# Two-layer encoder with three attention groups and two feed-forward blocks per layer

A Trainium2 kernel in raw Bass, and a series of changes to it. Each change is traced through the code, then its result is given.

Each of the two layers runs a feed-forward block, input projections, attention over 68 items, an output projection and a second feed-forward block, with one instruction stream per engine ordered by counting semaphores. In `items`, TensorE computes scores, transposes probabilities three iterations later and multiplies them with the values four iterations later; VectorE takes the maxima and the reciprocals of the sums, and ScalarE takes the exponentials and their sums. Every item belongs to a group: its head outputs collect in the PSUM bank `O_BANK`, ScalarE copies the finished group to `xg_hi`, and VectorE stores the remainder in `xg_lo` and raises `o_set`. Further products listed in `EXTRA` (latent queries, values and keys, then half of the output projection) are issued between the items. The function `nth` turns a count within a layer into the running count for which a wait asks.

## The inputs

The reference program's inputs, by name, type and shape:

~~~text
x_prompt: float32 [1, 512, 1024]
x_sample: float32 [1, 32, 1024]
cache_a_k: float32 [2, 1, 128, 4, 64]
cache_a_v: float32 [2, 1, 128, 4, 64]
cache_b_ckv: float32 [2, 1, 128, 256]
cache_b_krope: float32 [2, 1, 128, 32]
cache_c_k: float32 [2, 1, 128, 2, 64]
cache_c_v: float32 [2, 1, 128, 2, 64]
ffn1_norm: float32 [2, 1024]
ffn1_w_gu: float32 [2, 1024, 5632]
ffn1_w_down: float32 [2, 2816, 1024]
mix_norm: float32 [2, 1024]
w_in: float32 [2, 1024, 1952]
a_rel_bias: float32 [2, 257, 4]
b_q_norm: float32 [2, 384]
b_kv_norm: float32 [2, 256]
b_w_uq: float32 [2, 384, 8, 96]
b_w_uk: float32 [2, 256, 8, 64]
b_w_uv: float32 [2, 256, 8, 64]
c_sinks: float32 [2, 4]
t5_bias: float32 [32, 4]
w_out: float32 [2, 1024, 1024]
ffn2_norm: float32 [2, 1024]
ffn2_w_gu: float32 [2, 1024, 5632]
ffn2_w_down: float32 [2, 2816, 1024]
final_norm: float32 [1024]
~~~

## The kernel

This version passes the check below. Parts that the changes do not touch are left out, as marked.

~~~python
import math
from contextlib import ExitStack
import numpy as np
import concourse.bass as bass
from concourse import mybir
DEPTH, D, F = 2, 1024, 2816
SEQ, SAMPLE, PAST = 512, 32, 128
T = SEQ + SAMPLE
TK = T + PAST
HALF = T // 2
KHALF = TK // 2
P = 128
KD = D // P
NH = F // P
CHUNK = 64
CONSTS = 3 * P + CHUNK
HD = 64
AH, BH, CH, CKV = 4, 8, 4, 2
NOPE, ROPE = 64, 32
RQ, RKV = 384, 256
KQ, KKV = RQ // P, RKV // P
CLIP = 128
EPS = 1e-6
NEG = -1e30
MLA_SCALE = (NOPE + ROPE) ** -0.5
QK_SCALE = HD ** -0.5
UP_CHUNKS = 2 * NH
DOWN_SPLIT = (8, 7, 7)
DOWN_CHUNKS = KD * len(DOWN_SPLIT)
WIN_CHUNKS = 16
OUT_CHUNKS = KD
UP1 = 0
DOWN1 = UP1 + UP_CHUNKS
WIN = DOWN1 + DOWN_CHUNKS
WOUT = WIN + WIN_CHUNKS
UP2 = WOUT + OUT_CHUNKS
DOWN2 = UP2 + UP_CHUNKS
CHUNKS = DOWN2 + DOWN_CHUNKS
J_UP1, J_DOWN1 = 0, UP_CHUNKS
J_WIN = J_DOWN1 + KD
J_OUT = J_WIN + WIN_CHUNKS
J_UP2 = J_OUT + KD
J_DOWN2 = J_UP2 + UP_CHUNKS
JOBS = J_DOWN2 + KD
RAW, SPLIT, PAIRS, LEAD = 2, 4, 4, 3
STREAM = DEPTH * CHUNKS + LEAD
assert (STREAM - 1) % RAW == 0 and CHUNKS % SPLIT == 0 and JOBS % PAIRS == 0 and UP_CHUNKS % 4 == 0
W_CQ, W_CKV, W_KR, W_AV, W_CV, W_AK, W_AQ, W_CQC, W_CK = 0, 3, 5, 6, 8, 9, 11, 13, 15
G_MIX, G_FFN2, G_NEXT, G_Q, G_KV, GAINS = 0, KD, 2 * KD, 3 * KD, 3 * KD + KQ, 3 * KD + KQ + KKV
A_W, C_W = 4 * P, 2 * P + 1
S_W = SAMPLE + PAST
BIAS_A, BIAS_C = 0, AH * A_W
BIAS_SA = BIAS_C + CH * C_W
BIAS_SC = BIAS_SA + S_W
BIAS_W = BIAS_SC + S_W + 1
UQ_TILES = BH
M_UQ, M_UV, M_UK = 0, KQ * UQ_TILES * P, KQ * UQ_TILES * P + KKV * BH * HD
MLA_W = M_UK + KKV * 4 * P
QT = SEQ // P
ITEMS_AC = [(t, g, h) for t in range(QT) for g in "AC" for h in range(4)] + [(QT, g, 0) for g in "AC"]
ITEMS_B = [(t, "B", h) for t in range(QT) for h in range(BH)] + [(QT, "B", h) for h in (0, 4)]
ITEMS = ITEMS_AC + ITEMS_B
NI = len(ITEMS)
FIRST_B = len(ITEMS_AC)
GROUPS = 2 * (QT + 1)
S_RING, T_RING, P_RING = 3, 2, 3
TR_LAG, PV_LAG = 3, 4
LAGS = PV_LAG
assert S_RING == TR_LAG and (NI - 1) % S_RING < 2
def item_group(n):
    t, g, _ = ITEMS[n]
    return t + (QT + 1) * (g == "B")
def group_end(n):
    return item_group(n) if n + 1 == NI or item_group(n + 1) != item_group(n) else None
def place_in_group(n):
    return n - min(m for m in range(NI) if item_group(m) == item_group(n))
def by_vector(n):
    return n % 2 == 0 or ITEMS[n][0] == QT
def copies(n, vector):
    return sum(1 for i in range(n + 1) if by_vector(i) == vector)
WIN_FIRST = 8
WIN_PREPS = [("kv_sum", 0), ("q_sum", 0), ("key_rope", 0)] + [("value_rows", i) for i in range(QT + 1)]
WIN_SLOTS = [("job", c) for c in range(WIN_FIRST)]
for _i, _prep in enumerate(WIN_PREPS):
    WIN_SLOTS += [("job", WIN_FIRST + _i), _prep]
PREPS = len(WIN_SLOTS) - WIN_CHUNKS
assert len(WIN_SLOTS) % PAIRS == 0 and PREPS == QT + 4
def preps_until(slot):
    return sum(1 for kind, _ in WIN_SLOTS[:slot + 1] if kind != "job")
EXTRA_B = ([("uq", h, half) for h in range(BH) for half in range(2)] + [("uv", i, 0) for i in range(QT + 2)]
           + [("uk", k, half) for k in range(BH // 2) for half in range(2)])
EXTRA_OUT = [("out", m, half) for m in range(KD) for half in range(2)]
EXTRA = EXTRA_B + EXTRA_OUT
FIRST_OUT = len(EXTRA_B)
PER_CHUNK = 4
AT_END = 4
EXTRA_AT = (list(range(1, 1 + FIRST_OUT)) + list(range(FIRST_B + PV_LAG + 1, FIRST_B + PV_LAG + 1 + len(EXTRA_OUT) - AT_END))
            + list(range(NI, NI + AT_END)))
EXTRA_OF = {n: e for e, n in enumerate(EXTRA_AT)}
assert len(EXTRA_AT) == len(EXTRA)
def ends_chunk(e):
    return e >= FIRST_OUT and (e - FIRST_OUT) % PER_CHUNK == PER_CHUNK - 1
def extras_signalled(e):
    return sum(1 for i in range(e + 1) if not ends_chunk(i))
def extra_by_vector(e):
    return EXTRA[e][0] in ("uq", "out")
def extras_read(e, vector):
    return sum(1 for i in range(e + 1) if extra_by_vector(i) == vector)
def key_range(n):
    t, g, _ = ITEMS[n]
    first = max(0, t - 1) if g == "C" else 0
    return first * P, (t + 1 - first) * P
def score_width(n):
    t, g, _ = ITEMS[n]
    return (S_W if t == QT else key_range(n)[1]) + (g == "C")
def key_tiles(n):
    return 2 if ITEMS[n][0] == QT else key_range(n)[1] // P
def encoder_program(nc, x_in, w_stream, w_mla, gains_in, first_gain, tables_in, bias_in, consts_in,
                    ckv_cache_t, kr_cache_t, ak_cache_t, ck_cache_t, v_cache, rolls, outs):
    f32, f32r = mybir.dt.float32, mybir.dt.float32r
    ALU, ACT, AX = mybir.AluOpType, mybir.ActivationFunctionType, mybir.AxisListType.X
    y_out, ak_out, av_out, ckv_out, kr_out, ck_out, cv_out = outs
    with ExitStack() as ctx:
        def sb(name, shape, dt=f32, stack=ctx):
            return stack.enter_context(nc.sbuf_tensor(name, shape, dt))
        def sem(name):
            return ctx.enter_context(nc.semaphore(name))
# ... lines 128 to 179 left out
        def qb(h, columns):
            part, tile = divmod(h, BH // 2)
            return q_place[:, part, KD // 2 + tile, columns]
        banks = ctx.enter_context(nc.psum_tensor("banks", [P, 8, 512], f32))
        def pair(j, width=HALF):
            q = j % PAIRS
            return banks[:, 2 * q:2 * q + 2, 0:width]
        def halves(ap):
            return ap.rearrange("p (a b) -> p a b", a=2)
        S_BANKS, T_BANKS, O_BANK, X_BANKS = (0, 1, 2), (4, 5), 6, (3, 7)
        def extra_bank(e):
            return X_BANKS[e % 2]
# ... lines 192 to 231 left out
        LATE_Y = (5, 6, 7)
        NORMS = 3
        SPLIT_AFTER_HI = {1: 0, 3: 1}
        EARLY = 5
        TABLES = 7 * 16
        PL = {output_done: KD // 2, lo_split: CHUNKS, hi_split: CHUNKS, chunk_used: CHUNKS, result_read: JOBS, xg_hi_set: 3 * KD,
# ... lines 238 to 247 left out
        INIT = {lo_split: RAW, chunk_used: SPLIT, result_read: PAIRS, xg_hi_set: KD, xg_set: KD,
                sq_one: EARLY - 1, sq_sum: EARLY + 1}
        def nth(s, l, k):
            return l * PL[s] + (k + INIT.get(s, 0))
        def alone(eng):
            eng.wait_ge(const_loaded, 16)
# ... lines 254 to 271 left out
        def _(act):
            def split_hi(l, c, i=0):
                w = chunk_width(c)
                act.wait_ge(raw_loaded[c % RAW], l * (16 * CHUNKS // RAW) + (i * (4 // RAW * 16) + (c // RAW + 1) * 16))
                act.wait_ge(chunk_used, nth(chunk_used, l, i * 4 + (c + 1 - SPLIT)))
                nc.scalar.activation(w_hi[c % SPLIT][:, 0:w], raw[c % RAW][:, 0:w], ACT.Copy).then_inc(hi_split, 1)
            def root(l, k):
                act.wait_ge(norm_summed, nth(norm_summed, l, k + 1))
                nc.scalar.activation(halves(rstd[:, :]), pair(3), ACT.Sqrt, bias=epsb[:, 0:1], scale=1.0 / D).then_inc(rms_set, 1)
            def gained_hi(l, m, job, column):
                act.wait_ge(result_read, nth(result_read, l, job + m + 1))
                nc.scalar.activation(xg_hi[:, m, :], x[:, m, :], ACT.Copy, scale=column).then_inc(xg_hi_set, 1)
            def up_steps(l, which, c0, i):
                for s in range(4):
# ... lines 286 to 290 left out
            def up_last(l, which, c0):
                for s in range(UP_CHUNKS - 4, UP_CHUNKS):
                    split_hi(l, c0 + s + LEAD)
                    if s % 2 == 0:
                        act.wait_ge(result_read, nth(result_read, l, (J_UP2 if which else J_UP1) + s + 1))
                        nc.scalar.activation(gate[:, :], gate[:, :], ACT.Silu).then_inc(gate_silu, 1)
            def ffn(l, which):
                c_up, c_down = (UP2, DOWN2) if which else (UP1, DOWN1)
                root(l, N_UP2 if which else N_UP1)
                with act.Fori(0, NH // 2 - 1) as i:
                    up_steps(l, which, c_up, i)
                up_last(l, which, c_up)
                if not which:
                    act.wait_ge(gains_loaded, nth(gains_loaded, l, 16))
                for c in range(DOWN_CHUNKS):
                    split_hi(l, c_down + c + LEAD)
                    if c % 3 == 2:
                        m = c // 3
                        g = (G_NEXT if which else G_MIX) + m
                        gained_hi(l, m, J_DOWN2 if which else J_DOWN1, gains[:, g:g + 1])
            def prep_result(l, slot):
# ... lines 312 to 318 left out
                elif kind == "key_rope":
                    nc.scalar.activation(halves(kr[:, 0:T]), pair(slot), ACT.Copy).then_inc(prep_act, 1)
                else:
                    nc.scalar.activation(vac[0:rows, k, :], banks[0:rows, 2 * (slot % PAIRS), 0:3 * P], ACT.Copy).then_inc(prep_act, 1)
            def extra_result(l, e):
                kind, k, half = EXTRA[e]
                if EXTRA[e] == ("uv", 0, 0):
                    act.wait_ge(values_stored, nth(values_stored, l, 32))
                act.wait_ge(extra_done, nth(extra_done, l, e + 1))
                rows = SAMPLE if k == QT else P
                if kind == "uv":
                    nc.scalar.activation(vb[0:rows, k, :], banks[0:rows, extra_bank(e), :], ACT.Copy).then_inc(extra_act, 1)
                else:
                    for i in range(2):
                        done = nc.scalar.activation(kb[0:NOPE, 2 * k + i, half * KHALF:(half + 1) * KHALF],
                                                    banks[NOPE * i:NOPE * (i + 1), extra_bank(e), 0:KHALF], ACT.Copy)
                    done.then_inc(extra_act, 1)
            def items(l):
                for n in range(NI + LAGS):
                    m = n - TR_LAG
                    if 0 <= m < NI and not by_vector(m):
                        act.wait_ge(transposed, nth(transposed, l, m + 1))
                        if m >= P_RING:
                            act.wait_ge(head_done, nth(head_done, l, m - P_RING + 1))
                        k = key_tiles(m)
                        nc.scalar.activation(pts[m % P_RING][:, 0:k, :],
                                             banks[:, T_BANKS[m % T_RING], 0:k * P].rearrange("p (a b) -> p a b", b=P),
                                             ACT.Copy).then_inc(copied_act, 1)
                    if n < NI:
                        w = score_width(n)
                        act.wait_ge(max_set, nth(max_set, l, n + 1))
                        if n >= P_RING:
                            act.wait_ge(transposed, nth(transposed, l, n - P_RING + 1))
                        nc.scalar.activation(probs[n % P_RING][:, 0:w], banks[:, S_BANKS[n % S_RING], 0:w], ACT.Exp,
                                             bias=nmx[:, n:n + 1], accum_out=rs[:, n:n + 1]).then_inc(probs_set, 1)
                    if n in EXTRA_OF:
                        e = EXTRA_OF[n]
                        if not extra_by_vector(e):
                            extra_result(l, e)
                        elif ends_chunk(e):
                            split_hi(l, WOUT + SPLIT + (e - FIRST_OUT) // PER_CHUNK)
                    m = n - PV_LAG
                    if 0 <= m < NI and group_end(m) is not None:
                        g = group_end(m)
                        act.wait_ge(head_done, nth(head_done, l, m + 1))
                        part, bank = output_places(g, xg_hi, banks[:, O_BANK, :])
                        nc.scalar.activation(part, bank, ACT.Copy).then_inc(o_hi_set, 1)
            act.dma_start(gain0[:, :], first_gain).then_inc(gain_loaded, 16)
            for k in range(0, KD, 2):
                act.dma_start(x[:, k, :], x_in[:, k, :]).then_inc(x_loaded[k], 16)
            act.dma_start(consts[:, :], consts_in).then_inc(const_loaded, 16)
            split_hi(0, 0)
            act.wait_ge(gain_loaded, 16)
            for m in range(KD):
                act.wait_ge(x_loaded[m], 16)
                nc.scalar.activation(xg_hi[:, m, :], x[:, m, :], ACT.Copy, scale=gain0[:, m:m + 1]).then_inc(xg_hi_set, 1)
                if m == KD - 3:
                    split_hi(0, 1)
            split_hi(0, 2)
            for dst, old in rolls:
                act.dma_start(dst, old).then_inc(rolled, 16)
            act.wait_ge(const_loaded, 16)
            act.wait_ge(eps_set, 1)
            with act.Fori(0, DEPTH) as l:
# ... lines 383 to 389 left out
                act.dma_start(ckv[:, :, T:TK], ckv_cache_t[l]).then_inc(tables_loaded, 16)
                act.dma_start(kr[:, T:TK], kr_cache_t[l]).then_inc(tables_loaded, 16)
                act.dma_start(ak[:, :, T:TK], ak_cache_t[l]).then_inc(tables_loaded, 16)
                act.dma_start(ck[:, T:TK], ck_cache_t[l]).then_inc(tables_loaded, 16)
# ... lines 394 to 396 left out
                for slot, (kind, c) in enumerate(WIN_SLOTS):
                    if kind != "job":
                        prep_result(l, slot)
                        if kind == "key_rope":
                            act.wait_ge(prep_act, nth(prep_act, l, preps_until(slot)))
                            act.dma_start(kr_out[l], kr[0:ROPE, 0:T]).then_inc(stores, 16)
                        continue
                    split_hi(l, WIN + c + LEAD)
                    if W_CQ < c <= W_CQ + KQ:
                        m = c - 1 - W_CQ
                        act.wait_ge(zsq_sum, nth(zsq_sum, l, m + 1))
                        nc.scalar.activation(zq[:, m, :], zq[:, m, :], ACT.Copy, scale=gains[:, G_Q + m:G_Q + m + 1]).then_inc(zq_gained, 1)
                    if c == W_AQ:
                        act.wait_ge(result_read, nth(result_read, l, J_WIN + c))
# ... lines 411 to 431 left out
            for m in LATE_Y:
                nc.scalar.activation(x[:, m, :], x[:, m, :], ACT.Copy, scale=gains[:, G_NEXT + m:G_NEXT + m + 1]).then_inc(y_gained, 1)
            act.wait_ge(norm_summed, DEPTH * NORMS + 1)
            nc.scalar.activation(halves(rstd[:, :]), pair(0), ACT.Sqrt, bias=epsb[:, 0:1], scale=1.0 / D).then_inc(rms_set, 1)
# ... lines 436 to 458 left out
                def norm(k, job):
                    pool.wait_ge(norm_summed, nth(norm_summed, l, k + 1))
                    for m in range(KD):
                        pool.wait_ge(result_read, nth(result_read, l, job + m + 1))
                        square_and_add(x[:, m, :], sqacc[:, :], (sq_one, nth(sq_one, l, k * (KD - 1) + m)),
                                       (sq_sum, nth(sq_sum, l, k * KD + m)), m == 0)
# ... lines 465 to 485 left out
        def _(dve):
            def split_lo(l, c, i=0):
                w = chunk_width(c)
                dve.wait_ge(hi_split, nth(hi_split, l, i * 4 + (c + 1)))
                nc.vector.scalar_tensor_tensor(w_lo[c % SPLIT][:, 0:w], raw[c % RAW][:, 0:w], 1.0,
                                               w_hi[c % SPLIT][:, 0:w].bitcast(f32), ALU.mult, ALU.subtract).then_inc(lo_split, 1)
            def gained_lo(m, column):
                nc.vector.scalar_tensor_tensor(xg_lo[:, m, :], x[:, m, :], column, xg_hi[:, m, :].bitcast(f32),
                                               ALU.mult, ALU.subtract).then_inc(xg_set, 1)
            def reciprocal_root(l, k):
                dve.wait_ge(rms_set, nth(rms_set, l, k + 1))
                nc.vector.reciprocal(rstd[:, :], rstd[:, :]).then_inc(rstd_set, 1)
                alone(dve)
                dve.wait_ge(rstd_set, nth(rstd_set, l, k + 1))
# ... lines 500 to 512 left out
            def up_as(tile):
                return up[:, :] if len(tile.shape) == 2 else up[:, :].unsqueeze(1)
            def ffn(l, which):
                c_up, c_down = (UP2, DOWN2) if which else (UP1, DOWN1)
                j_down = J_DOWN2 if which else J_DOWN1
                reciprocal_root(l, N_UP2 if which else N_UP1)
                with dve.Fori(0, NH // 2 - 1) as i:
                    for s in range(4):
                        split_lo(l, c_up + s + LEAD, i)
                        dve.wait_ge(chunk_used, nth(chunk_used, l, i * 4 + (c_up + s + 1)))
                        tile = bass.ds(i * 2 + s // 2, 1)
                        hidden_step(l, which, s, i, h_hi[:, tile, :], h_lo[:, tile, :])
                for s in range(UP_CHUNKS - 4, UP_CHUNKS):
                    split_lo(l, c_up + s + LEAD)
                    dve.wait_ge(chunk_used, nth(chunk_used, l, c_up + s + 1))
                    hidden_step(l, which, s, 0, h_hi[:, s // 2, :], h_lo[:, s // 2, :])
                for c in range(DOWN_CHUNKS):
                    split_lo(l, c_down + c + LEAD)
                    if c % 3 == 2:
                        m = c // 3
                        dve.wait_ge(chunk_used, nth(chunk_used, l, c_down + c + 1))
                        nc.vector.scalar_tensor_tensor(halves(x[:, m, :]), pair(m), 0.5, halves(x[:, m, :]), ALU.mult, ALU.add).then_inc(result_read, 1)
                        dve.wait_ge(result_read, nth(result_read, l, j_down + m + 1))
                        dve.wait_ge(xg_hi_set, nth(xg_hi_set, l, (N_UP2 if which else N_UP1) * KD + m + 1))
                        g = (G_NEXT if which else G_MIX) + m
                        gained_lo(m, gains[:, g:g + 1])
            def output_gained_lo(l, m):
                dve.wait_ge(result_read, nth(result_read, l, J_OUT + m + 1))
                dve.wait_ge(xg_hi_set, nth(xg_hi_set, l, N_WIN * KD + m + 1))
                gained_lo(m, gains[:, G_FFN2 + m:G_FFN2 + m + 1])
            def extra_result(l, e):
                kind, k, half = EXTRA[e]
                columns = slice(half * HALF, (half + 1) * HALF)
                if ends_chunk(e):
                    dve.wait_ge(chunk_used, nth(chunk_used, l, WOUT + (e - FIRST_OUT) // PER_CHUNK + 1))
                else:
                    dve.wait_ge(extra_done, nth(extra_done, l, extras_signalled(e)))
                if kind == "uq":
                    nc.vector.tensor_tensor(qb(k, columns), banks[:, extra_bank(e), 0:HALF], tab[:, columns], ALU.mult).then_inc(extra_dve, 1)
                else:
                    nc.vector.scalar_tensor_tensor(x[:, k, columns], banks[:, extra_bank(e), 0:HALF], 1.0, x[:, k, columns],
                                                   ALU.mult, ALU.add).then_inc(extra_dve, 1)
            def items(l):
                for n in range(NI + LAGS):
                    if n < NI:
                        t, g, h = ITEMS[n]
                        w = score_width(n)
                        scores = banks[:, S_BANKS[n % S_RING], 0:w]
                        dve.wait_ge(scored, nth(scored, l, n + 1))
                        if g == "A":
                            b = BIAS_SA if t == QT else BIAS_A + h * A_W + A_W - w
                            nc.vector.tensor_tensor(scores, scores, bias[:, b:b + w], ALU.add).then_inc(biased, 1)
                            dve.wait_ge(biased, nth(biased, l, 1 + sum(1 for i in range(n) if ITEMS[i][1] == "A")))
                        nc.vector.tensor_reduce(nmx[:, n:n + 1], scores, AX, ALU.max, negate=True).then_inc(max_set, 1)
                    m = n - 1
                    if 0 <= m < NI:
                        dve.wait_ge(probs_set, nth(probs_set, l, m + 1))
                        nc.vector.reciprocal(rinv[:, m:m + 1], rs[:, m:m + 1]).then_inc(sum_inv, 1)
                    m = n - TR_LAG
                    if 0 <= m < NI and by_vector(m):
                        dve.wait_ge(transposed, nth(transposed, l, m + 1))
                        if m >= P_RING:
                            dve.wait_ge(head_done, nth(head_done, l, m - P_RING + 1))
                        bank = banks[:, T_BANKS[m % T_RING], :]
                        if ITEMS[m][0] == QT:
                            nc.vector.tensor_copy(pts[m % P_RING][0:SAMPLE, 0, :], bank[0:SAMPLE, 0:P])
                            nc.vector.tensor_copy(pts[m % P_RING][:, 1, :], bank[:, P:2 * P]).then_inc(copied_dve, 1)
                        else:
                            k = key_tiles(m)
                            nc.vector.tensor_copy(pts[m % P_RING][:, 0:k, :], bank[:, 0:k * P].rearrange("p (a b) -> p a b", b=P)).then_inc(copied_dve, 1)
                    h = n - (FIRST_B - BH - 2)
                    if 0 <= h < BH:
                        if h == 0:
                            dve.wait_ge(extra_done, nth(extra_done, l, EXTRA.index(("uk", 0, 0))))
                        nc.vector.tensor_copy(kb[NOPE:P, h, :], kr[NOPE:P, :]).then_inc(keys_set, 1)
                    if n in EXTRA_OF and extra_by_vector(EXTRA_OF[n]):
                        e = EXTRA_OF[n]
                        extra_result(l, e)
                        if ends_chunk(e):
                            split_lo(l, WOUT + SPLIT + (e - FIRST_OUT) // PER_CHUNK)
                    m = n - PV_LAG
                    if 0 <= m < NI and group_end(m) is not None:
                        g = group_end(m)
                        dve.wait_ge(o_hi_set, nth(o_hi_set, l, g + 1))
                        part, bank = output_places(g, xg_lo, banks[:, O_BANK, :])
                        hi_part, _ = output_places(g, xg_hi, banks[:, O_BANK, :])
                        nc.vector.tensor_tensor(part, bank, hi_part.bitcast(f32), ALU.subtract).then_inc(o_set, 1)
            nc.vector.memset(epsb[:, :], EPS).then_inc(eps_set, 1)
            dve.sem_inc(lo_split, RAW)
            dve.sem_inc(result_read, PAIRS)
            split_lo(0, 0)
            for m in range(KD):
                dve.wait_ge(xg_hi_set, m + 1)
                gained_lo(m, gain0[:, m:m + 1])
                if m == KD - 2:
                    split_lo(0, 1)
            for m in range(EARLY, KD):
                place = gate if m == EARLY else up
                if m > EARLY + 1:
                    dve.wait_ge(late_sq, 2 * (m - EARLY) - 1)
                nc.vector.tensor_tensor(place[:, :], x[:, m, :], x[:, m, :], ALU.mult).then_inc(late_sq, 1)
                if m > EARLY:
                    dve.wait_ge(late_sq, 2 * (m - EARLY))
                    nc.vector.tensor_tensor(gate[:, :], gate[:, :], up[:, :], ALU.add).then_inc(late_sq, 1)
            split_lo(0, 2)
            with dve.Fori(0, DEPTH) as l:
                ffn(l, 0)
                reciprocal_root(l, N_WIN)
                for slot, (kind, c) in enumerate(WIN_SLOTS):
# ... lines 622 to 628 left out
                    if kind == "key_rope":
                        dve.wait_ge(prep_act, nth(prep_act, l, preps_until(WIN_SLOTS.index(("q_sum", 0)))))
                        nc.vector.reciprocal(up[:, :], up[:, :]).then_inc(latent_rstd, 1)
                        dve.wait_ge(latent_rstd, nth(latent_rstd, l, 2))
# ... lines 633 to 639 left out
                    if c in range(W_AQ, W_AQ + 2) or c in range(W_CQC, W_CQC + 2):
                        place = aq[:, c - W_AQ, :] if c < W_CQC else cq[:, c - W_CQC, :]
                        nc.vector.scalar_tensor_tensor(halves(place), pair(slot), QK_SCALE, halves(rstd[:, :]), ALU.mult, ALU.mult).then_inc(result_read, 1)
                        continue
                    place = (zq[:, c - W_CQ, :] if c < W_CKV else ckv[:, c - W_CKV, 0:T] if c < W_KR else kr[:, 0:T] if c < W_AV
                             else vt[:, c - W_AV, :] if c < W_AK else ak[:, c - W_AK, 0:T] if c < W_AQ else ck[:, 0:T])
                    nc.vector.tensor_tensor(halves(place), pair(slot), halves(rstd[:, :]), ALU.mult).then_inc(result_read, 1)
                    if c == W_KR:
                        dve.wait_ge(tables_loaded, nth(tables_loaded, l, TABLES))
                        dve.wait_ge(result_read, nth(result_read, l, J_WIN + c + 1))
                        nc.vector.scalar_tensor_tensor(kr[:, 0:T], kr[:, 0:T], 1.0, tab[:, :], ALU.mult, ALU.mult).then_inc(rope_part, 1)
                split_lo(l, WOUT + LEAD)
                items(l)
# ... lines 653 to 673 left out
        def _(pe):
# ... lines 675 to 693 left out
            def sum_of(acc, job):
                for half in range(2):
                    done = mm(banks[:, 2 * (job % PAIRS) + half, 0:HALF], ones, acc[:, half * HALF:(half + 1) * HALF], start=True, stop=True)
                return done
# ... lines 698 to 711 left out
            def ffn(l, which):
                c_up, c_down, j_up, j_down = (UP2, DOWN2, J_UP2, J_DOWN2) if which else (UP1, DOWN1, J_UP1, J_DOWN1)
                first_jobs(l, c_up, j_up, N_UP2 if which else N_UP1)
                with pe.Fori(1, NH // 2) as i:
                    for s in range(4):
                        job8(l, c_up + s, j_up + s, i)
                with pe.Fori(0, KD // 4) as i:
                    for s in range(4 * len(DOWN_SPLIT)):
                        m, part = divmod(s, len(DOWN_SPLIT))
                        if part == 0:
                            pe.wait_ge(result_read, nth(result_read, l, i * 4 + (j_down + m + 1 - PAIRS)))
                        k0 = sum(DOWN_SPLIT[:part])
                        k1 = k0 + DOWN_SPLIT[part]
                        pe.wait_ge(lo_split, nth(lo_split, l, i * (4 * len(DOWN_SPLIT)) + (c_down + s + 1)))
                        if m == 0:
                            pe.wait_ge(h_set, nth(h_set, l, which * NH + k1))
                        for k in range(k0, k1):
                            done = tile_products(m, s % SPLIT, k - k0, h_hi[:, k, :], h_lo[:, k, :], k == 0, k == NH - 1)
                        done.then_inc(chunk_used, 1)
            def free_pair(l, slot):
                kind, c = WIN_SLOTS[slot - PAIRS]
                if kind == "job":
                    pe.wait_ge(result_read, nth(result_read, l, J_WIN + c + 1))
                else:
                    pe.wait_ge(prep_act, nth(prep_act, l, preps_until(slot - PAIRS)))
            def prep_unit(l, slot):
# ... lines 738 to 744 left out
                elif kind == "key_rope":
                    pe.wait_ge(rope_part, nth(rope_part, l, 1))
                    for half in range(2):
                        done = mm(banks[:, bank + half, 0:HALF], sel[NOPE:P, :], kr[NOPE:P, half * HALF:(half + 1) * HALF], start=True, stop=True)
                else:
                    if k == 0:
                        pe.wait_ge(result_read, nth(result_read, l, J_WIN + W_CV + 1))
                    rows = SAMPLE if k == QT else P
                    for m in range(3):
                        done = nc.tensor.transpose(banks[0:rows, bank, m * P:(m + 1) * P], vt[:, m, k * P:k * P + rows], ident)
                done.then_inc(prep_done, 1)
            def extra_product(l, e):
                kind, k, half = EXTRA[e]
                bank = extra_bank(e)
                before = e - 2
                if before >= 0:
# ... lines 761 to 764 left out
                if kind == "uq":
                    for c in range(KQ):
                        at = M_UQ + (c * UQ_TILES + k) * P
                        done = mm(banks[:, bank, 0:HALF], mla_quv[:, at:at + P], zq[:, c, half * HALF:(half + 1) * HALF],
                                  start=c == 0, stop=c == KQ - 1)
                elif kind == "uv":
                    rows = SAMPLE if k == QT else P
                    at = k * P if k <= QT else T
                    for c in range(KKV):
                        w = M_UV + c * BH * HD
                        done = mm(banks[0:rows, bank, :], ckv[:, c, at:at + rows], mla_quv[:, w:w + BH * HD], start=c == 0, stop=c == KKV - 1)
                elif kind == "uk":
                    for c in range(KKV):
                        at = (c * 4 + k) * P
                        done = mm(banks[:, bank, 0:KHALF], mla_k[:, at:at + P], ckv[:, c, half * KHALF:(half + 1) * KHALF],
                                  start=c == 0, stop=c == KKV - 1)
                else:
                    o = e - FIRST_OUT
                    c = WOUT + o // PER_CHUNK
                    if o == 0:
                        pe.wait_ge(o_set, nth(o_set, l, QT + 1))
                    if o % PER_CHUNK == 0:
                        pe.wait_ge(lo_split, nth(lo_split, l, c + 1))
                    columns = slice(half * HALF, (half + 1) * HALF)
                    for f in range(KD // 2):
                        wk = slice(((k % 2) * (KD // 2) + f) * P, ((k % 2) * (KD // 2) + f + 1) * P)
                        for step, (w, v) in enumerate(((w_hi, xg_hi), (w_hi, xg_lo), (w_lo, xg_hi))):
                            done = mm(banks[:, bank, 0:HALF], w[c % SPLIT][:, wk], v[:, f, columns],
                                      start=f == 0 and step == 0, stop=f == KD // 2 - 1 and step == 2)
                done.then_inc(chunk_used if ends_chunk(e) else extra_done, 1)
            def output_job(l, m):
                c = WOUT + OUT_CHUNKS // 2 + m // 2
                if m % 2 == 0:
                    pe.wait_ge(lo_split, nth(lo_split, l, c + 1))
                if m >= PAIRS:
                    pe.wait_ge(result_read, nth(result_read, l, J_OUT + m + 1 - PAIRS))
                for f in range(KD // 2):
                    k = KD // 2 + f
                    if m == 0:
                        tile_products(m, c % SPLIT, f, xg_hi[:, k, :], xg_lo[:, k, :], f == 0, f == KD // 2 - 1, (0,))
                if m == 0:
                    pe.wait_ge(o_set, nth(o_set, l, GROUPS))
                for f in range(KD // 2):
                    k = KD // 2 + f
                    done = tile_products(m, c % SPLIT, (m % 2) * (KD // 2) + f, xg_hi[:, k, :], xg_lo[:, k, :], f == 0, f == KD // 2 - 1,
                                         (1,) if m == 0 else (0, 1))
                    if m == KD - 1 and f < KD // 2 - 1:
                        done.then_inc(input_free, 1)
                done.then_inc(chunk_used if m % 2 == 1 else output_done, 1)
            def scores(l, n):
                t, g, h = ITEMS[n]
                bank = S_BANKS[n % S_RING]
                if t < QT:
                    first, w = key_range(n)
                    q, keys, out = slice(t * P, (t + 1) * P), slice(first, first + w), banks[:, bank, 0:w]
                    if g == "A":
                        r = slice(HD * (h % 2), HD * (h % 2) + HD)
# ... lines 822 to 847 left out
            def transpose_probs(l, n):
# ... lines 849 to 852 left out
                pe.wait_ge(normed, nth(normed, l, n + 1))
                bank, p = T_BANKS[n % T_RING], probs[n % P_RING]
                if ITEMS[n][0] == QT:
                    nc.tensor.transpose(banks[0:SAMPLE, bank, 0:P], p[:, 0:SAMPLE], ident)
                    done = nc.tensor.transpose(banks[:, bank, P:2 * P], p[:, SAMPLE:S_W], ident)
                else:
                    for k in range(key_tiles(n)):
                        done = nc.tensor.transpose(banks[:, bank, k * P:(k + 1) * P], p[:, k * P:(k + 1) * P], ident)
                done.then_inc(transposed, 1)
            def value_tile(g, h, row, rows):
                if g == "B":
                    return vb[0:rows, row, HD * h:HD * h + HD]
                at = HD * h if g == "A" else AH * HD + HD * (h // (CH // CKV))
                return vac[0:rows, row, at:at + HD]
            def times_values(l, n):
                t, kind, h = ITEMS[n]
                g = item_group(n)
                copied = copied_dve if by_vector(n) else copied_act
                pe.wait_ge(copied, nth(copied, l, copies(n, by_vector(n))))
                if g >= 1:
                    pe.wait_ge(o_set, nth(o_set, l, g))
                bank = O_BANK
                i0 = place_in_group(n)
                def place(i, columns):
                    return banks[HD * (i % 2):HD * (i % 2) + HD, bank, P * (i // 2):P * (i // 2) + columns]
                if t < QT:
                    tiles = key_tiles(n)
                    for k in range(tiles):
                        row = key_range(n)[0] // P + k
                        done = mm(place(i0, P), value_tile(kind, h, row, P), pts[n % P_RING][:, k, :], start=k == 0, stop=k == tiles - 1)
                else:
                    for i in range(4):
                        q = slice(SAMPLE * i, SAMPLE * (i + 1))
                        out = place(4 * i0 + i, SAMPLE)
                        mm(out, value_tile(kind, h + i, QT + 1, P), pts[n % P_RING][:, 1, q], start=True, stop=False)
                        done = mm(out, value_tile(kind, h + i, QT, SAMPLE), pts[n % P_RING][0:SAMPLE, 0, q], start=False, stop=True)
                done.then_inc(head_done, 1)
            def items(l):
                for n in range(NI + LAGS):
                    if n == FIRST_B:
                        pe.wait_ge(keys_set, nth(keys_set, l, BH))
                        pe.wait_ge(extra_act, nth(extra_act, l, PL[extra_act]))
                    if 0 <= n - TR_LAG < NI:
                        transpose_probs(l, n - TR_LAG)
                    if n < NI:
                        scores(l, n)
                    if n in EXTRA_OF:
                        extra_product(l, EXTRA_OF[n])
                    if 0 <= n - PV_LAG < NI:
                        times_values(l, n - PV_LAG)
            pe.sem_inc(chunk_used, SPLIT)
            with pe.Fori(0, DEPTH) as l:
# ... lines 905 to 907 left out
                    kind, c = WIN_SLOTS[slot]
                    free_pair(l, slot)
                    if kind == "job":
                        job8(l, WIN + c, J_WIN + c, slot=slot)
                    else:
                        prep_unit(l, slot)
                pe.wait_ge(result_read, nth(result_read, l, J_OUT))
                pe.wait_ge(prep_act, nth(prep_act, l, PREPS))
                pe.wait_ge(zq_gained, nth(zq_gained, l, KQ))
                pe.wait_ge(latent_set, nth(latent_set, l, KKV))
                pe.wait_ge(tables_loaded, nth(tables_loaded, l, TABLES))
                pe.wait_ge(mla_loaded, nth(mla_loaded, l, 32))
                items(l)
                alone(pe)
                pe.wait_ge(extra_dve, nth(extra_dve, l, PL[extra_dve]))
                pe.wait_ge(o_set, nth(o_set, l, GROUPS - 2))
                for m in range(KD):
                    output_job(l, m)
                ffn(l, 1)
            pe.wait_ge(sq_sum, DEPTH * NORMS * KD + INIT[sq_sum])
            pe.wait_ge(result_read, DEPTH * JOBS + PAIRS)
            sum_of(sqacc, 0).then_inc(norm_summed, 1)
def chunk_width(c):
    c %= CHUNKS
    for start in (DOWN1, DOWN2):
        if start <= c < start + DOWN_CHUNKS:
            return DOWN_SPLIT[(c - start) % len(DOWN_SPLIT)] * P
    return 8 * P
def output_places(g, part, bank):
    f = 4 * (g // (QT + 1))
    t = g % (QT + 1)
    rows = P if t < QT else SAMPLE
    return part[:, f:f + 4, t * P:t * P + rows], bank.rearrange("p (a b) -> p a b", b=P)[:, :, 0:rows]
def t5_bucket(rel):
    half, exact = 16, 8
    n = np.abs(rel)
    large = exact + (np.log(np.maximum(n, 1).astype(np.float32) / np.float32(exact)) / np.float32(math.log(P / exact))
                     * np.float32(half - exact)).astype(np.int32)
    return np.where(rel > 0, half, 0) + np.where(n < exact, n, np.minimum(large, half - 1))
def kernel(**inputs):
    import concourse.bacc as bacc
    from concourse.bass_utils import run_bass_kernel_spmd
    a = {k: np.asarray(v) for k, v in inputs.items()}
    def stream():
        stream = np.zeros((STREAM, P, 8 * P), np.float32)
        out = stream[:DEPTH * CHUNKS].reshape(DEPTH, CHUNKS, P, 8 * P)
        def eight(w):
            return w.reshape(KD, P, -1, P).transpose(2, 1, 0, 3).reshape(-1, P, 8 * P)
        for l in range(DEPTH):
            for up0, down0, gu, down in ((UP1, DOWN1, "ffn1_w_gu", "ffn1_w_down"), (UP2, DOWN2, "ffn2_w_gu", "ffn2_w_down")):
# ... lines 958 to 960 left out
                d = a[down][l].reshape(NH, P, KD, P).transpose(2, 1, 0, 3)
                for part, n in enumerate(DOWN_SPLIT):
                    k = sum(DOWN_SPLIT[:part])
                    out[l, down0 + part:down0 + DOWN_CHUNKS:len(DOWN_SPLIT), :, :n * P] = d[:, :, k:k + n].reshape(KD, P, n * P)
            w = a["w_in"][l]
            at = np.cumsum([0, 256, 256, 256, RQ, RKV, ROPE, 256, 128, 128])
# ... lines 967 to 972 left out
            w = a["w_out"][l]
            b0, c0 = AH * HD, (AH + BH) * HD
            for start, rows in ((WOUT, np.concatenate([w[:b0], w[c0:]], 0)), (WOUT + OUT_CHUNKS // 2, w[b0:c0])):
                tiles = rows.reshape(KD // 2, P, KD // 2, 2, P).transpose(2, 1, 3, 0, 4)
                out[l, start:start + OUT_CHUNKS // 2] = tiles.reshape(OUT_CHUNKS // 2, P, 8 * P)
        return stream
# ... lines 979 to 985 left out
    def feature_tiles(v):
        return np.swapaxes(v.reshape(*v.shape[:-1], -1, P), -1, -2)
    def gains():
        follows = np.concatenate([a["ffn1_norm"][1:], a["final_norm"][None]], 0)
        return np.concatenate([feature_tiles(v) for v in (a["mix_norm"], a["ffn2_norm"], follows, a["b_q_norm"], a["b_kv_norm"])], -1)
# ... lines 991 to 1026 left out
    def cached_columns(c, tiles):
        return c.reshape(DEPTH, PAST, tiles, P).transpose(0, 3, 2, 1)
    arrays = {
# ... lines 1030 to 1033 left out
        "kr_cache_t": np.tile(a["cache_b_krope"][:, 0].transpose(0, 2, 1), (1, P // ROPE, 1)),
# ... lines 1035 to 1041 left out
    for name, v in (arrays | old).items():
        fed[name] = np.ascontiguousarray(v, dtype=np.float32)
        aps[name] = nc.dram_tensor(name, fed[name].shape, mybir.dt.float32, kind="ExternalInput").ap()
    def output(name, shape):
        return nc.dram_tensor(name, shape, mybir.dt.float32, kind="ExternalOutput").ap()
# ... lines 1047 to 1052 left out
    r = run_bass_kernel_spmd(nc, [fed], core_ids=[0]).results[0]
    def rows(name):
        v = np.asarray(r[name])
        if v.ndim == 3 and name != "y_out":
            return np.swapaxes(v, -1, -2)
        v = np.moveaxis(v, -1, -3)
        return np.swapaxes(v, -1, -2).reshape(*v.shape[:-2], -1)
    y, ak, av, ckv, kr, ck, cv = (rows(n) for n in ("y_out", "ak_out", "av_out", "ckv_out", "kr_out", "ck_out", "cv_out"))
    def heads(v):
        return v.reshape(*v.shape[:-1], -1, HD)[:, None]
    def rolled(name, new):
        return heads(np.concatenate([np.asarray(r["rolled_" + name]), new[:, SEQ:]], 1))
# ... lines 1065 to 1069 left out
~~~

## The check

Each version is built for the chip and then run in the instruction-level simulator with its race detector on. The run must end, and the outputs must be finite and agree with the reference within bounds. A version can fail by a data race (a PSUM bank conflict among them), a semaphore race, a deadlock, NaN or inf, wrong values, a read of memory that it has not written, or a refusal by the build. The simulator fills memory that was never written with NaN and refuses most reads of bytes that still belong to an earlier tile.

## Change 1, to the kernel above

~~~diff
--- before.py
+++ after.py
@@ -62,7 +62,7 @@
 ITEMS = ITEMS_AC + ITEMS_B
 NI = len(ITEMS)
 FIRST_B = len(ITEMS_AC)
-GROUPS = 2 * (QT + 1)
+GROUPS = 4 * (QT + 1)
 S_RING, T_RING, P_RING = 3, 2, 3
 TR_LAG, PV_LAG = 3, 4
 LAGS = PV_LAG
~~~

The change raises the constant `GROUPS` from `2 * (QT + 1)` to `4 * (QT + 1)`. Two things are to be checked: whether `item_group` and `group_end` make `items` raise `o_set` as often as every TensorE wait built on `GROUPS` asks, and whether the per-layer counts that `nth` uses for `o_set` and `o_hi_set` equal the raises made in one layer.

`item_group` returns `t + (QT + 1) * (g == "B")`. With `QT` at 4 it takes ten values over the 68 items, and `group_end` is set only at the last item of each. In one layer ScalarE therefore raises `o_hi_set` ten times and VectorE raises `o_set` ten times. `GROUPS` appears in neither function. `times_values` asks for at most 9 and `extra_product` for 5, so `items` ends. TensorE then meets `pe.wait_ge(o_set, nth(o_set, l, GROUPS - 2))`, which now asks for 18 against ten raises; `output_job` would ask for 20.

The per-layer counts do not soften this. In layer 0 `l * PL[s]` is zero and `INIT` holds no entry for `o_set`, so the target is 18.

The next raise would come from VectorE's `items` in layer 1. Before it stands that layer's `ffn(l, 0)`, which waits for `chunk_used` of layer 1, raised by TensorE products behind the blocked wait. `output_done`, raised in `output_job`, lies behind it too. TensorE and VectorE wait for each other.

Verdict: it deadlocks.

Result: the version deadlocked.

~~~text
DeadlockException: Deadlock detected!
simulate(): machine quiescent with 8 timeline(s) still parked — deadlock:
  Core 0: DVE waits for PE, PE waits for DVE.
  The program has branches, so an instruction said to be still to come may never run.
  Core 0: DVE is stuck at I-3466 (TensorScalarPtr, kernel.py:658): output_done (Sem141) is 0 and must be >= 1. PE I-7402 (Matmult, kernel.py:681) would add 1, but comes 25 instructions after I-7374, where PE is stuck; 3 more instructions would add to it.
  Core 0: PE is stuck at I-7374 (RegisterAlu, just before kernel.py:681): o_set (Sem161) is 10 and must be >= 18. DVE I-2850 (TensorTensor, kernel.py:599) adds 1 on each pass of its loop, and DVE is stuck in that loop at I-3466; 9 more instructions would add to it.
[cut]
~~~

## Change 2, to the kernel above

~~~diff
--- before.py
+++ after.py
@@ -351,6 +351,11 @@
                             act.wait_ge(transposed, nth(transposed, l, n - P_RING + 1))
                         nc.scalar.activation(probs[n % P_RING][:, 0:w], banks[:, S_BANKS[n % S_RING], 0:w], ACT.Exp,
                                              bias=nmx[:, n:n + 1], accum_out=rs[:, n:n + 1]).then_inc(probs_set, 1)
+                    h = n - (FIRST_B - BH)
+                    if 0 <= h < BH:
+                        if h == 0:
+                            act.wait_ge(extra_done, nth(extra_done, l, EXTRA.index(("uk", 0, 0))))
+                        nc.scalar.activation(kb[NOPE:P, h, :], kr[NOPE:P, :], ACT.Copy).then_inc(keys_set, 1)
                     if n in EXTRA_OF:
                         e = EXTRA_OF[n]
                         if not extra_by_vector(e):
@@ -580,11 +585,6 @@
                         else:
                             k = key_tiles(m)
                             nc.vector.tensor_copy(pts[m % P_RING][:, 0:k, :], bank[:, 0:k * P].rearrange("p (a b) -> p a b", b=P)).then_inc(copied_dve, 1)
-                    h = n - (FIRST_B - BH - 2)
-                    if 0 <= h < BH:
-                        if h == 0:
-                            dve.wait_ge(extra_done, nth(extra_done, l, EXTRA.index(("uk", 0, 0))))
-                        nc.vector.tensor_copy(kb[NOPE:P, h, :], kr[NOPE:P, :]).then_inc(keys_set, 1)
                     if n in EXTRA_OF and extra_by_vector(EXTRA_OF[n]):
                         e = EXTRA_OF[n]
                         extra_result(l, e)
~~~

The change moves the eight copies of `kr[NOPE:P, :]` into `kb[NOPE:P, h, :]` from VectorE to ScalarE and starts them two iterations later. Two things are to be checked: whether ScalarE's waits order the copies after every write of `kr` and every earlier use of the bytes of `kb`, and whether `keys_set` reaches TensorE's wait at `FIRST_B` without a cycle of waits.

ScalarE itself makes the last write of `kr[:, 0:T]`, the `key_rope` copy, and waits for its `prep_act` before the store to `kr_out`. The cache columns `kr[:, T:TK]` are counted in `tables_loaded`, for which TensorE waits before `items(l)`. `EXTRA.index(("uk", 0, 0))` is 16 + 6 = 22, so the copies follow 22 `extra_done` raises, all made behind that wait. They cover every "uq" and "uv" product. The Trainium skill's page "TensorE: Matmul & The Clock Gate" states that matmuls complete in program order, so the previous layer's scores have also finished with `kb`. The "uk" results fill rows 0 to 63, the copies rows 64 to 127. In iteration 34 VectorE and ScalarE wait for `scored` 35 and `max_set` 35, which rest on scores behind TensorE's wait for `keys_set`, so the next layer's writes of `kr` follow the copies. The orders hold.

The copies stand in iterations 26 to 33, since `FIRST_B - BH` is 34 - 8. The 22nd extra is issued in iteration 22. ScalarE's iteration 33 asks for `max_set` 34 and `transposed` 31, which rest on TensorE's iteration 33. TensorE asks for `keys_set` 8 only at the head of iteration 34, so all eight raises arrive without it.

Verdict: it passes the check.

Result: the version passed the check.

## Change 3, to the kernel above

~~~diff
--- before.py
+++ after.py
@@ -883,7 +883,7 @@
                 else:
                     for i in range(4):
                         q = slice(SAMPLE * i, SAMPLE * (i + 1))
-                        out = place(4 * i0 + i, SAMPLE)
+                        out = place(i, SAMPLE)
                         mm(out, value_tile(kind, h + i, QT + 1, P), pts[n % P_RING][:, 1, q], start=True, stop=False)
                         done = mm(out, value_tile(kind, h + i, QT, SAMPLE), pts[n % P_RING][0:SAMPLE, 0, q], start=False, stop=True)
                 done.then_inc(head_done, 1)
~~~

The change makes `times_values` place the four head outputs of a `QT` item with `place(i, SAMPLE)` instead of `place(4 * i0 + i, SAMPLE)`. Two things are to be checked: whether items that share an `item_group` at `QT` write separate parts of `O_BANK`, and whether every part of `O_BANK` that `output_places` returns for that group holds that group's own results.

Group 4 holds items 32 ("A") and 33 ("C"), with `i0` at 0 and 1. `place` maps index i to rows `HD * (i % 2)` and columns `P * (i // 2)`. With `place(i, SAMPLE)` both items use indices 0 to 3: columns 0 to 31 and 128 to 159. Each matmul pair begins with `start=True`, which overwrites, as the Trainium skill's page "PSUM — Partial Sum Buffer" says of a first matmul. Item 33 therefore replaces item 32's four heads. ScalarE copies the group only after `head_done` for item 33, so the "A" results are gone.

`output_places` returns all four tiles of the bank for group 4, columns 0 to 31 of each, and fills `part[:, 0:4, 512:544]`. Tiles 0 and 1 hold "C" heads where "A" heads belong. Tiles 2 and 3 were last written by indices 4 to 7 of group 3, so they hold the "C" heads of query tile 3. Nothing read is unwritten.

Group 9 repeats this with "B" heads 0 to 3 and 4 to 7. The 32 sample columns receive wrong attention outputs, and layer 1 projects sample keys and values from them.

Verdict: it gives wrong values.

Result: the version gave wrong values.

~~~text
output 0 (1, 512, 1024): relative error 1.260e-05 (under 2e-2 is asked for); farthest at (0, 492, 636): 0.6414344906806946 for 0.6415446400642395
output 1 (1, 32, 1024): relative error 9.044e-01 (under 2e-2 is asked for); farthest at (0, 4, 430): 1.8520567417144775 for -2.4006540775299072
output 2 (2, 1, 512, 4, 64): relative error 4.573e-06 (under 2e-2 is asked for); farthest at (1, 0, 294, 0, 32): -0.4283920228481293 for -0.4283486604690552
output 3 (2, 1, 512, 4, 64): relative error 4.556e-06 (under 2e-2 is asked for); farthest at (1, 0, 492, 2, 56): 0.7758848071098328 for 0.7759280800819397
output 4 (2, 1, 512, 256): relative error 4.872e-06 (under 2e-2 is asked for); farthest at (1, 0, 492, 77): -0.3690672814846039 for -0.36911165714263916
[cut]
~~~

## Change 4, to the kernel above

~~~diff
--- before.py
+++ after.py
@@ -62,14 +62,14 @@
 ITEMS = ITEMS_AC + ITEMS_B
 NI = len(ITEMS)
 FIRST_B = len(ITEMS_AC)
-GROUPS = 2 * (QT + 1)
+GROUPS = 4 * (QT + 1)
 S_RING, T_RING, P_RING = 3, 2, 3
 TR_LAG, PV_LAG = 3, 4
 LAGS = PV_LAG
 assert S_RING == TR_LAG and (NI - 1) % S_RING < 2
 def item_group(n):
-    t, g, _ = ITEMS[n]
-    return t + (QT + 1) * (g == "B")
+    t, g, h = ITEMS[n]
+    return 2 * t + (g == "C" or h >= 4) + GROUPS // 2 * (g == "B")
 def group_end(n):
     return item_group(n) if n + 1 == NI or item_group(n + 1) != item_group(n) else None
 def place_in_group(n):
@@ -361,7 +361,7 @@
                     if 0 <= m < NI and group_end(m) is not None:
                         g = group_end(m)
                         act.wait_ge(head_done, nth(head_done, l, m + 1))
-                        part, bank = output_places(g, xg_hi, banks[:, O_BANK, :])
+                        part, bank = output_places(g, xg_hi, banks[:, O_BANK, :], g % 2)
                         nc.scalar.activation(part, bank, ACT.Copy).then_inc(o_hi_set, 1)
             act.dma_start(gain0[:, :], first_gain).then_inc(gain_loaded, 16)
             for k in range(0, KD, 2):
@@ -594,8 +594,8 @@
                     if 0 <= m < NI and group_end(m) is not None:
                         g = group_end(m)
                         dve.wait_ge(o_hi_set, nth(o_hi_set, l, g + 1))
-                        part, bank = output_places(g, xg_lo, banks[:, O_BANK, :])
-                        hi_part, _ = output_places(g, xg_hi, banks[:, O_BANK, :])
+                        part, bank = output_places(g, xg_lo, banks[:, O_BANK, :], g % 2)
+                        hi_part, _ = output_places(g, xg_hi, banks[:, O_BANK, :], g % 2)
                         nc.vector.tensor_tensor(part, bank, hi_part.bitcast(f32), ALU.subtract).then_inc(o_set, 1)
             nc.vector.memset(epsb[:, :], EPS).then_inc(eps_set, 1)
             dve.sem_inc(lo_split, RAW)
@@ -920,7 +920,7 @@
                 items(l)
                 alone(pe)
                 pe.wait_ge(extra_dve, nth(extra_dve, l, PL[extra_dve]))
-                pe.wait_ge(o_set, nth(o_set, l, GROUPS - 2))
+                pe.wait_ge(o_set, nth(o_set, l, GROUPS - 4))
                 for m in range(KD):
                     output_job(l, m)
                 ffn(l, 1)
@@ -933,11 +933,11 @@
         if start <= c < start + DOWN_CHUNKS:
             return DOWN_SPLIT[(c - start) % len(DOWN_SPLIT)] * P
     return 8 * P
-def output_places(g, part, bank):
-    f = 4 * (g // (QT + 1))
-    t = g % (QT + 1)
+def output_places(g, part, bank, half):
+    t = g % (GROUPS // 2) // 2
+    f = 4 * (g // (GROUPS // 2)) + 2 * (g % 2)
     rows = P if t < QT else SAMPLE
-    return part[:, f:f + 4, t * P:t * P + rows], bank.rearrange("p (a b) -> p a b", b=P)[:, :, 0:rows]
+    return part[:, f:f + 2, t * P:t * P + rows], bank.rearrange("p (a b) -> p a b", b=P)[:, 2 * half:2 * half + 2, 0:rows]
 def t5_bucket(rel):
     half, exact = 16, 8
     n = np.abs(rel)
~~~

The change doubles `GROUPS`, splits each group of `item_group` in two, and makes `output_places` move half of `O_BANK` into two tiles, chosen by `g % 2`. Two things are to be checked: whether `place` in `times_values` writes the half of `O_BANK` that `output_places` reads for that group, and whether the `o_set` wait in `extra_product` covers every group its products read.

The new `item_group` gives "A" and "C" separate numbers, so groups 0 and 1 hold items 0 to 3 and 4 to 7, and `place_in_group` runs from 0 to 3 in both. `place(i0, P)` uses columns `P * (i // 2)`, so both groups write columns 0 to 255 of bank 6. `output_places` reads tiles `2 * half:2 * half + 2`: columns 0 to 255 for group 0, but columns 256 to 511 for group 1. A `pair` job covers 272 columns of the bank and the value rows cover `3 * P`, 384. Columns 384 to 511 belonged to `place` indices 6 and 7, which no longer occur. ScalarE's copy for group 1, in iteration 7 + 4 = 11, therefore reads PSUM that was never written. The "C" heads it should move lie in columns 0 to 255, so a chip would move wrong data as well.

`extra_product` still asks for `QT + 1`, 5, while "A" and "C" make ten groups. Its first "out" product stands in iteration 39. In iteration 38 `times_values` handles item 34, group 10, and waits for `o_set` 10. That order holds, but the copy in iteration 11 comes first.

Verdict: it reads memory that it has not written, or goes out of bounds.

Result: the version read memory that it had not written, or went out of bounds.

~~~text
RuntimeError: Attempt to read data for psum tensor banks (id: 1) accessed memory that's partially uninitialized
~~~

## Change 5, to the kernel above

~~~diff
--- before.py
+++ after.py
@@ -920,7 +920,7 @@
                 items(l)
                 alone(pe)
                 pe.wait_ge(extra_dve, nth(extra_dve, l, PL[extra_dve]))
-                pe.wait_ge(o_set, nth(o_set, l, GROUPS - 2))
+                pe.wait_ge(o_set, nth(o_set, l, GROUPS - 4))
                 for m in range(KD):
                     output_job(l, m)
                 ffn(l, 1)
~~~

The change lowers TensorE's `o_set` wait between `items` and the `output_job` loop from `GROUPS - 2` to `GROUPS - 4`. Two things are to be checked: whether the columns of `xg_hi` and `xg_lo` that `output_job` reads before its own `o_set` wait are ordered after their writes, and whether the banks that `output_job` writes are ordered after the last reads of them.

The last items, 66 and 67, belong to group 9, and `times_values` makes TensorE wait for `o_set` 9 before their products. When `items(l)` ends, groups 0 to 8 are therefore stored, whether the next wait asks for 8 or 6. Before its own wait, `output_job` with m = 0 works with `(0,)` on half 0, columns 0 to 271 of tiles 4 to 7. `output_places` fills those in groups 5, 6 and 7. Group 9's columns 512 to 543 are in half 1, read after `nth(o_set, l, GROUPS)`. The reads are ordered.

The banks hold as well. For items 66 and 67 TensorE waited for `copied_dve`, so banks 4 and 5 are read out. VectorE issues those copies after its wait for `probs_set` 68, so ScalarE has finished with score banks 0, 1 and 2. Banks 3 and 7 are covered by `extra_act` at `FIRST_B` and the unchanged `extra_dve` wait. `O_BANK` is 6, in the pair of m = 3, and is last read by the tenth `o_set` raise, for which m = 0 already waits.

Verdict: it passes the check.

Result: the version passed the check.

## Change 6, on top of change 2

~~~diff
--- before.py
+++ after.py
@@ -62,7 +62,7 @@
 ITEMS = ITEMS_AC + ITEMS_B
 NI = len(ITEMS)
 FIRST_B = len(ITEMS_AC)
-GROUPS = 2 * (QT + 1)
+GROUPS = 4 * (QT + 1)
 S_RING, T_RING, P_RING = 3, 2, 3
 TR_LAG, PV_LAG = 3, 4
 LAGS = PV_LAG
@@ -366,7 +366,7 @@
                     if 0 <= m < NI and group_end(m) is not None:
                         g = group_end(m)
                         act.wait_ge(head_done, nth(head_done, l, m + 1))
-                        part, bank = output_places(g, xg_hi, banks[:, O_BANK, :])
+                        part, bank = output_places(g, xg_hi, banks[:, O_BANK, :], g % 2)
                         nc.scalar.activation(part, bank, ACT.Copy).then_inc(o_hi_set, 1)
             act.dma_start(gain0[:, :], first_gain).then_inc(gain_loaded, 16)
             for k in range(0, KD, 2):
@@ -594,8 +594,8 @@
                     if 0 <= m < NI and group_end(m) is not None:
                         g = group_end(m)
                         dve.wait_ge(o_hi_set, nth(o_hi_set, l, g + 1))
-                        part, bank = output_places(g, xg_lo, banks[:, O_BANK, :])
-                        hi_part, _ = output_places(g, xg_hi, banks[:, O_BANK, :])
+                        part, bank = output_places(g, xg_lo, banks[:, O_BANK, :], g % 2)
+                        hi_part, _ = output_places(g, xg_hi, banks[:, O_BANK, :], g % 2)
                         nc.vector.tensor_tensor(part, bank, hi_part.bitcast(f32), ALU.subtract).then_inc(o_set, 1)
             nc.vector.memset(epsb[:, :], EPS).then_inc(eps_set, 1)
             dve.sem_inc(lo_split, RAW)
@@ -782,7 +782,7 @@
                     o = e - FIRST_OUT
                     c = WOUT + o // PER_CHUNK
                     if o == 0:
-                        pe.wait_ge(o_set, nth(o_set, l, QT + 1))
+                        pe.wait_ge(o_set, nth(o_set, l, GROUPS // 2))
                     if o % PER_CHUNK == 0:
                         pe.wait_ge(lo_split, nth(lo_split, l, c + 1))
                     columns = slice(half * HALF, (half + 1) * HALF)
@@ -883,7 +883,7 @@
                 else:
                     for i in range(4):
                         q = slice(SAMPLE * i, SAMPLE * (i + 1))
-                        out = place(4 * i0 + i, SAMPLE)
+                        out = place(i, SAMPLE)
                         mm(out, value_tile(kind, h + i, QT + 1, P), pts[n % P_RING][:, 1, q], start=True, stop=False)
                         done = mm(out, value_tile(kind, h + i, QT, SAMPLE), pts[n % P_RING][0:SAMPLE, 0, q], start=False, stop=True)
                 done.then_inc(head_done, 1)
@@ -920,7 +920,7 @@
                 items(l)
                 alone(pe)
                 pe.wait_ge(extra_dve, nth(extra_dve, l, PL[extra_dve]))
-                pe.wait_ge(o_set, nth(o_set, l, GROUPS - 2))
+                pe.wait_ge(o_set, nth(o_set, l, GROUPS - 4))
                 for m in range(KD):
                     output_job(l, m)
                 ffn(l, 1)
@@ -933,11 +933,11 @@
         if start <= c < start + DOWN_CHUNKS:
             return DOWN_SPLIT[(c - start) % len(DOWN_SPLIT)] * P
     return 8 * P
-def output_places(g, part, bank):
-    f = 4 * (g // (QT + 1))
-    t = g % (QT + 1)
+def output_places(g, part, bank, half):
+    t = g % (GROUPS // 2) // 2
+    f = 4 * (g // (GROUPS // 2)) + 2 * (g % 2)
     rows = P if t < QT else SAMPLE
-    return part[:, f:f + 4, t * P:t * P + rows], bank.rearrange("p (a b) -> p a b", b=P)[:, :, 0:rows]
+    return part[:, f:f + 2, t * P:t * P + rows], bank.rearrange("p (a b) -> p a b", b=P)[:, 2 * half:2 * half + 2, 0:rows]
 def t5_bucket(rel):
     half, exact = 16, 8
     n = np.abs(rel)
~~~

The change doubles `GROUPS`, makes `output_places` move the half of `O_BANK` chosen by `g % 2`, places `QT` heads with `place(i, SAMPLE)`, and resets two `o_set` waits. Two things are to be checked: whether the groups `item_group` numbers raise `o_set` to `GROUPS // 2` before `extra_product` needs it, and whether `output_places` reads and fills exactly the parts belonging to each group.

`item_group` is unchanged, so "A" and "C" still form five groups, ending at items 7, 15, 23, 31 and 33. VectorE raises `o_set` for them in iterations up to 33 + 4 = 37, five raises. The first "out" product, e = 30, is issued in iteration 39 and now waits for `GROUPS // 2`, 10. The sixth raise belongs to group 5, which ends at item 41: its `head_done` comes from TensorE's iteration 45, and VectorE raises `o_set` in its own iteration 45.

TensorE is held in iteration 39. VectorE's iteration 39 runs `extra_result` for e = 30 and waits for `extra_done` 31, which that held product would raise after the 30 earlier ones. TensorE needs VectorE's iteration 45, VectorE needs TensorE's iteration 39, and the circle closes with `o_set` at 5.

`output_places` is faulty as well. With these numbers, group 1 (query tile 1) goes to tile 0's columns, group 4 goes to tile 2's, and each group moves half its heads; `place(i, SAMPLE)` also overwrites "A" heads. These reads touch only written columns, and the products using the results stand behind the held wait, so the deadlock is met first.

Verdict: it deadlocks.

Result: the version deadlocked.

~~~text
DeadlockException: Deadlock detected!
simulate(): machine quiescent with 7 timeline(s) still parked — deadlock:
  Core 0: PE waits for DVE, DVE waits for PE.
  The program has branches, so an instruction said to be still to come may never run.
  Core 0: PE is stuck at I-6652 (RegisterAlu, just before kernel.py:792): o_set (Sem161) is 5 and must be >= 10. DVE I-2859 (TensorTensor, kernel.py:599) adds 1 on each pass of its loop, and DVE is stuck in that loop at I-3150; 9 more instructions would add to it.
  Core 0: DVE is stuck at I-3150 (TensorScalarPtr, kernel.py:558): extra_done (Sem146) is 30 and must be >= 31. PE I-5992 (Matmult, kernel.py:768) adds 1 on each pass of its loop, and PE is stuck in that loop at I-6652; 41 more instructions would add to it.
[cut]
~~~
